# A change to a kernel

A Trainium2 kernel in Tile. Each change is traced through the code before it is run; then its result is given, and at the end why.

## The inputs

From the reference program:

~~~python
D_MODEL = 1024
BATCH = 1
SEQ = 2048
DEPTH = 1
PLE_DIM = 256
EXPAND = 2
D_MIX = EXPAND * D_MODEL
GLA_WIDTH = D_MIX // 2
GLA_HEADS = 4
GLA_KEY_WIDTH = GLA_WIDTH // 2
GLA_HEAD_K = GLA_KEY_WIDTH // GLA_HEADS
GLA_HEAD_V = GLA_WIDTH // GLA_HEADS
GLA_GATE_RANK = 16
GLA_GATE_NORMALIZER = 16.0
GLA_CHUNK = 64
SSD_WIDTH = D_MIX - GLA_WIDTH
SSD_HEAD_DIM = 64
SSD_HEADS = SSD_WIDTH // SSD_HEAD_DIM
SSD_GROUPS = 2
SSD_HEADS_PER_GROUP = SSD_HEADS // SSD_GROUPS
SSD_STATE = 128
SSD_CONV = 4
SSD_CHUNK = 64
SSD_CONV_DIM = SSD_WIDTH + 2 * SSD_GROUPS * SSD_STATE
EPS = 1e-6
SPLIT_SIZES = (GLA_KEY_WIDTH, GLA_KEY_WIDTH, GLA_WIDTH, GLA_WIDTH, GLA_GATE_RANK, SSD_WIDTH, SSD_CONV_DIM, SSD_HEADS)
D_IN_PROJ = sum(SPLIT_SIZES)
kernel_name = 'hymba_gla_ssd_hybrid_block'
_first_inputs = setup_inputs
_narrow_inputs = setup_inputs
~~~

The reference program's inputs, by name, type and shape:

~~~text
x: float32 [1, 2048, 1024]
p: float32 [1, 1, 2048, 256]
norm_w: float32 [1, 1024]
w_in: float32 [1, 1024, 5664]
gla_gate_up: float32 [1, 16, 512]
gla_gate_b: float32 [1, 512]
gla_norm_w: float32 [1, 256]
conv_w: float32 [1, 4, 1536]
conv_b: float32 [1, 1536]
dt_bias: float32 [1, 16]
a_log: float32 [1, 16]
d_skip: float32 [1, 16]
ssd_norm_w: float32 [1, 1024]
w_out: float32 [1, 2048, 1024]
w_pe: float32 [1, 256, 1024]
w_pe_gate: float32 [1, 1024, 1024]
pe_norm_w: float32 [1, 1024]
final_norm_w: float32 [1024]
~~~

## The kernel

This version passes the check below. Parts that the changes do not touch are left out, as marked.

~~~python
from contextlib import ExitStack
import concourse.bass as bass
from concourse import mybir
from concourse._compat import with_exitstack
F32 = mybir.dt.float32
F32R = mybir.dt.float32r
BF16 = mybir.dt.bfloat16
I32 = mybir.dt.int32
AF = mybir.ActivationFunctionType
ALU = mybir.AluOpType
PSUM = bass.MemoryType.PSUM
DRAM = bass.MemoryType.DRAM
P = 128
D = 1024
KT = D // P
TB = 512
NT = TB // P
EPS = 1e-6
GH = 4
SCALE_K = P ** -0.5
C_NW, C_PW, C_FW, C_SW, C_GW, C_D, C_CW, C_CB, C_DTB, C_AL = 0, 8, 16, 24, 32, 34, 42, 90, 102, 118
C_N = 134
M_ID, M_TRI, M_ONE, M_N = 0, 128, 256, 384
SB = {"tmp": 6, "wraw": 2, "whi": 4, "wlo": 4, "rb": 1, "urb": 1, "v": 2, "bc": 2, "sg": 1, "qm": 2, "km": 2, "kn": 1, "st": 2,
      "bt": 1, "ctl": 1, "xs": 1, "cb": 1, "bn": 1, "xd": 2, "xe": 1, "ec": 1, "em": 4, "sq": 1, "lrT": 1}
T_B, T_C, T_XS, T_Z, T_Q, T_K = 0, 2, 4, 12, 20, 24
@with_exitstack
def hybrid_kernel(ctx, tc, x_nat, x_t, p_t, w_t, w_n0, w_n, w_o, w_g, w_p, prm, gup, cst, out):
    nc = tc.nc
    mm = nc.tensor.matmul
    act = nc.scalar.activation
    tt = nc.vector.tensor_tensor
    stt = nc.vector.scalar_tensor_tensor
    NB = x_t.shape[0]
    const = ctx.enter_context(tc.tile_pool(name="const", bufs=1))
    state = ctx.enter_context(tc.tile_pool(name="state", bufs=1))
    big = ctx.enter_context(tc.tile_pool(name="big", bufs=1))
    wp = ctx.enter_context(tc.tile_pool(name="wp", bufs=2))
    sb = ctx.enter_context(tc.tile_pool(name="sb", bufs=2))
    sm = ctx.enter_context(tc.tile_pool(name="sm", bufs=2))
    psd = ctx.enter_context(tc.tile_pool(name="psd", bufs=4, space=PSUM))
    pss = ctx.enter_context(tc.tile_pool(name="pss", bufs=4, space=PSUM))
    dr = ctx.enter_context(tc.tile_pool(name="dr", bufs=2, space=DRAM))
    cf = const.tile([P, M_N], F32, name="cf")
    pr = const.tile([P, C_N], F32, name="pr")
    nc.sync.dma_start(out=pr, in_=prm)
    ht0 = big.tile([P, KT, TB], F32, name="ht", tag="ht")
    raw0 = wp.tile([P, 1152], F32, name="wraw", tag="wraw", bufs=SB["wraw"])
# ... lines 49 to 57 left out
    rst = const.tile([P, TB], BF16, name="rst")
    maski = const.tile([P, P], I32, name="maski")
    eps1 = const.tile([P, 1], F32, name="eps1")
    nc.vector.memset(eps1, EPS)
    eps4 = const.tile([P, 1], F32, name="eps4")
    nc.vector.memset(eps4, 4.0 * EPS)
    aneg = const.tile([P, 16], F32, name="aneg")
    act(out=aneg[:, 0:1], in_=eps1, func=AF.Exp)
    hcw = const.tile([P, 60], F32, name="hcw")
    hgw = const.tile([P, 2], F32, name="hgw")
    gst = const.tile([P, 512], F32R, name="gst")
    def late_consts():
        nc.gpsimd.memset(rst, 1.0)
        nc.gpsimd.memset(rst.rearrange("p (a b) -> p a b", b=P)[:, :, 0:1], 0.0)
        nc.vector.tensor_copy(out=maski, in_=tri)
        nc.vector.tensor_scalar_mul(out=hcw, in0=pr[:, C_CW:C_CW + 60], scalar1=0.5)
        nc.vector.tensor_scalar_mul(out=hgw, in0=pr[:, C_GW:C_GW + 2], scalar1=0.5)
        graw = sb.tile([P, 512], F32, name="graw", tag="tmp", bufs=SB["tmp"])
        nc.sync.dma_start(out=graw, in_=gup)
        nc.scalar.copy(out=gst, in_=graw)
        for r in (32, 96):
            tt(out=gst[r:r + 32], in0=graw[r:r + 32], in1=gst[r:r + 32].bitcast(F32), op=ALU.subtract)
    def first_loads():
        for k in range(4, KT):
            nc.sync.dma_start(out=ht0[:, k, :], in_=x_t[0, :, k, :])
    lrn = state.tile([P, NT, 4, 32], F32, name="lrn")
    nc.gpsimd.memset(lrn, 0.0)
    nc.gpsimd.memset(lrn[:, :, 0:2, 16:17], 1.0)
    am = state.tile([P, NT, P], F32, name="am")
    nc.gpsimd.memset(am, 0.0)
    halo = state.tile([P, 12, 3], F32, name="halo")
    gT = []
    for h in range(GH):
        t = state.tile([P, 256], F32, name=f"gT{h}")
        nc.gpsimd.memset(t, 0.0)
        gT.append(t)
    sS = []
    for g in range(2):
        t = state.tile([P, 512], F32, name=f"sS{g}")
        nc.gpsimd.memset(t, 0.0)
        sS.append(t)
    gD = []
    for h in range(GH):
        t = sm.tile([P, NT + 1], F32, name="gD", tag=f"gD{h}", bufs=2)
        nc.gpsimd.memset(t, 0.0)
        gD.append(t)
    LAST_TAGS = {KT - 4: ("qm", "km", "qm", "km"), KT - 3: ("em", "em", "em", "em")}
    plan = []
    for b in range(NB):
        def natural(src):
            plan.extend((src[i], 1152 if src is w_n0 else 1024, None) for i in range(2))
        def tseq(lst, tags=None):
            plan.extend((s, 1024, tags) for s in lst)
        def oseq(q):
            plan.extend((w_o[q, i], 1024, None) for i in range(4))
        natural(w_n0)
        if b == 0:
            natural(w_n[0])
        tseq([w_t[T_B], w_t[T_C]] + [w_t[T_XS + i] for i in range(2)])
        if b:
            natural(w_n[0])
        tseq([w_t[T_XS + i] for i in range(2, 4)])
        tseq([w_t[T_Q], w_t[T_K]])
        natural(w_n[1])
        tseq([w_t[T_Z + i] for i in range(4)])
        natural(w_n[2])
        tseq([w_t[T_Q + 1], w_t[T_K + 1]])
        tseq([w_t[T_B + 1], w_t[T_C + 1]])
        oseq(2)
        tseq([w_t[T_XS + 4 + i] for i in range(2)])
        natural(w_n[3])
        tseq([w_t[T_XS + 4 + i] for i in range(2, 4)])
        natural(w_n[4])
        tseq([w_t[T_Q + 2], w_t[T_K + 2]])
        oseq(0)
        natural(w_n[5])
        natural(w_n[6])
        tseq([w_t[T_Q + 3], w_t[T_K + 3]])
        tseq([w_t[T_Z + 4 + i] for i in range(4)])
        oseq(1)
        oseq(3)
        for i in range(8):
            if i % 4 == 0:
                tseq([w_p[i // 4]])
            tseq([w_g[i]], LAST_TAGS.get(i) if b == NB - 1 else None)
    ready = []
    cursor = [0]
    def prep_w(raw=None):
        if cursor[0] == len(plan):
            return
        src, n, tags = plan[cursor[0]]
        cursor[0] += 1
        if raw is None:
            raw = wp.tile([P, n], F32, name="wraw", tag="wraw", bufs=SB["wraw"])
# ... lines 152 to 154 left out
        for i in range(2):
            pool, th, tl = (sb, tags[2 * i], tags[2 * i + 1]) if tags else (wp, "whi", "wlo")
            hi = pool.tile([P, hn], F32R, name="whi", tag=th, bufs=SB[th])
            lo = pool.tile([P, hn], F32R, name="wlo", tag=tl, bufs=SB[tl])
            s = raw[:, i * hn:(i + 1) * hn]
            nc.scalar.copy(out=hi, in_=s)
            tt(out=lo, in0=s, in1=hi.bitcast(F32), op=ALU.subtract)
            res.append((hi, lo))
        ready.append(res)
    def take_w():
        while len(ready) < 2 and cursor[0] < len(plan):
            prep_w()
        return ready.pop(0)
    side = []
    def step():
        for g in list(side):
            try:
                next(g)
            except StopIteration:
                side.remove(g)
    def drain(g):
        while g in side:
            step()
    def dense_t(rhi, rlo, n=TB, wt=None):
        ps = psd.tile([P, TB], F32, name="psd")[:, 0:n]
        wt = wt or take_w()
        for i in range(2):
            hi, lo = wt[i]
            for kk in range(4):
                k = 4 * i + kk
                sl = slice(kk * P, (kk + 1) * P)
                mm(out=ps, lhsT=hi[:, sl], rhs=rhi(k), start=(k == 0), stop=False)
                mm(out=ps, lhsT=hi[:, sl], rhs=rlo(k), start=False, stop=False)
                mm(out=ps, lhsT=lo[:, sl], rhs=rhi(k), start=False, stop=(k == KT - 1))
        return ps
    def dense_n(n, ug):
        per = 2 if n == 256 else 1
        banks = [psd.tile([P, TB], F32, name="psd") for _ in range(NT // per)]
        outs = [banks[t // per][:, (t % per) * n:(t % per + 1) * n] for t in range(NT)]
        for i in range(2):
            wt = take_w()
            for t in range(NT):
                for kk in range(4):
                    k = 4 * i + kk
                    hi, lo = wt[kk // 2]
                    sl = slice((kk % 2) * n, (kk % 2 + 1) * n)
                    ts = slice(t * P, (t + 1) * P)
                    first = k == 0 and t % per == 0
                    last = k == KT - 1
                    mm(out=outs[t], lhsT=ug(0, k)[:, ts], rhs=hi[:, sl], start=first, stop=False,
                       skip_group_check=True)
                    mm(out=outs[t], lhsT=ug(0, k)[:, ts], rhs=lo[:, sl], start=False, stop=False,
                       skip_group_check=True)
                    mm(out=outs[t], lhsT=ug(1, k)[:, ts], rhs=hi[:, sl], start=False, stop=last,
                       skip_group_check=True)
            if i == 0:
                step()
        return banks, outs
    def rsqrt_tiny(s, n, scale, eps):
        ms = sm.tile([P, n], F32, name="ms", tag="ms")
        nc.vector.tensor_scalar(out=ms, in0=s, scalar1=scale, scalar2=eps, op0=ALU.mult, op1=ALU.add)
        y = sm.tile([P, n], F32, name="yy", tag="yy")
        sh = sm.tile([P, n], I32, name="sh", tag="sh")
# ... lines 218 to 221 left out
        q = sm.tile([P, n], F32, name="qq", tag="qq")
        c = 0.375 ** 0.5
        tt(out=q, in0=y, in1=y, op=ALU.mult)
        stt(out=q, in0=q, scalar=c, in1=ms, op0=ALU.mult, op1=ALU.mult)
        stt(out=q, in0=q, scalar=-1.25 / c, in1=q, op0=ALU.add, op1=ALU.mult)
        stt(out=y, in0=q, scalar=1.875, in1=y, op0=ALU.add, op1=ALU.mult)
        tt(out=q, in0=y, in1=y, op=ALU.mult)
        stt(out=q, in0=q, scalar=-0.5, in1=ms, op0=ALU.mult, op1=ALU.mult)
        stt(out=y, in0=q, scalar=1.5, in1=y, op0=ALU.add, op1=ALU.mult)
        return y
    def rstd_ln(ps, scale, eps_ap, n=TB, tag="rb"):
        ms = sb.tile([P, n], F32, name="rms", tag="tmp", bufs=SB["tmp"])
        act(out=ms, in_=ps, func=AF.Identity, scale=scale, bias=eps_ap)
        y = sb.tile([P, n], F32, name="rbc", tag=tag, bufs=SB[tag])
        act(out=y, in_=ms, func=AF.Ln)
        act(out=y, in_=y, func=AF.Exp, scale=-0.5)
        q = sb.tile([P, n], F32, name="rq", tag="tmp", bufs=SB["tmp"])
        act(out=q, in_=y, func=AF.Square)
        stt(out=q, in0=q, scalar=-0.5, in1=ms, op0=ALU.mult, op1=ALU.mult)
        stt(out=y, in0=q, scalar=1.5, in1=y, op0=ALU.add, op1=ALU.mult)
        return y
    def sum_bc(*parts, n=TB):
        ps = pss.tile([P, TB], F32, name="pss")[:, 0:n]
        for i, a in enumerate(parts):
            mm(out=ps, lhsT=ones, rhs=a, start=(i == 0), stop=(i == len(parts) - 1))
        return ps
    def rstd_tok(parts, scale, eps, n=TB):
        nt = n // P
        ps = pss.tile([P, TB], F32, name="pss")
        for i, a in enumerate(parts):
            for t in range(nt):
                mm(out=ps[:, t:t + 1], lhsT=a[:, t * P:(t + 1) * P], rhs=ones[:, 0:1],
                   start=(i == 0 and t == 0), stop=(i == len(parts) - 1), skip_group_check=True)
        return rsqrt_tiny(ps[:, 0:nt], nt, scale, eps)
    def bcast_tok(rs, nt=NT):
        dg = sb.tile([P, nt, P], F32, name="dg", tag="tmp", bufs=SB["tmp"])
        for t in range(nt):
            nc.vector.tensor_scalar_mul(out=dg[:, t, :], in0=ident, scalar1=rs[:, t:t + 1])
        return sum_bc(dg.rearrange("p a b -> p (a b)"), n=nt * P)
    class SumSq:
        def __init__(self, eng=None, tag="sq"):
            self.acc = None
            self.tag = tag
            self.eng = eng or nc.gpsimd
        def add(self, src, cs=slice(0, TB), last=False):
            if self.acc is None:
                self.acc = sb.tile([P, TB], F32, name="sq0", tag=self.tag, bufs=SB[self.tag])
                act(out=self.acc, in_=src, func=AF.Square)
                return
            sq = sb.tile([P, cs.stop - cs.start], F32, name="sqt", tag="tmp", bufs=SB["tmp"])
            act(out=sq, in_=src, func=AF.Square)
            if last:
                return (self.acc[:, cs], sq)
            self.eng.tensor_tensor(out=self.acc[:, cs], in0=self.acc[:, cs], in1=sq, op=ALU.add)
    def u_scale_steps(b, res):
        ss = sm.tile([P, NT], F32, name="uss", tag="uss")
        for t in range(NT):
            xn = wp.tile([P, D], F32, name="xn", tag="wraw", bufs=SB["wraw"])
# ... lines 280 to 285 left out
        ps = bcast_tok(rs)
        rb = sb.tile([P, TB], F32, name="urb", tag="urb", bufs=SB["urb"])
        nc.scalar.copy(out=rb, in_=ps)
        res.append(rb)
    def u_steps(b, rb, res, src=None):
        u = big.tile([P, 2, KT, TB], F32R, name="u", tag="u")
        res.append(u)
        for k in range(KT):
            xp = sb.tile([P, TB], F32, name="xp", tag="tmp", bufs=SB["tmp"])
            if src is None:
                nc.sync.dma_start(out=xp, in_=x_t[b, :, k, :])
            stt(out=xp, in0=xp if src is None else src[:, k, :], scalar=pr[:, C_NW + k:C_NW + k + 1], in1=rb, op0=ALU.mult, op1=ALU.mult)
            nc.scalar.copy(out=u[:, 0, k, :], in_=xp)
            eng = nc.gpsimd if src is None or k % 2 else nc.vector
            eng.tensor_tensor(out=u[:, 1, k, :], in0=xp, in1=u[:, 0, k, :].bitcast(F32), op=ALU.subtract)
            yield
    corr = []
    def halo_corr():
        w = hcw[:, 0:48].rearrange("p (c j) -> p c j", j=4)
        c = sm.tile([P, 12, 3], F32, name="corr", tag="corr", bufs=1)
        q = sm.tile([P, 12, 2], F32, name="corq", tag="corq", bufs=1)
        mul = nc.gpsimd.tensor_tensor
        mul(out=c, in0=halo, in1=w[:, :, 0:1].broadcast_to([P, 12, 3]), op=ALU.mult)
        for j in (1, 2):
            n = 3 - j
            mul(out=q[:, :, 0:n], in0=halo[:, :, j:3], in1=w[:, :, j:j + 1].broadcast_to([P, 12, n]), op=ALU.mult)
            mul(out=c[:, :, 0:n], in0=c[:, :, 0:n], in1=q[:, :, 0:n], op=ALU.add)
        corr[:] = [c]
    def conv_silu(ps, cc, dst):
        acc = sb.tile([P, TB], F32, name="acc", tag="tmp", bufs=SB["tmp"])
        w = lambda j: hcw[:, cc * 4 + j:cc * 4 + j + 1]
        act(out=acc, in_=ps, func=AF.Identity, scale=w(3), bias=hcw[:, 48 + cc:49 + cc])
        for j in (2, 1, 0):
            s = 3 - j
            stt(out=acc[:, s:TB], in0=ps[:, 0:TB - s], scalar=w(j), in1=acc[:, s:TB],
                op0=ALU.mult, op1=ALU.add)
        if corr:
            tt(out=acc[:, 0:3], in0=acc[:, 0:3], in1=corr[0][:, cc, :], op=ALU.add)
        nc.vector.tensor_copy(out=halo[:, cc, :], in_=ps[:, TB - 3:TB])
        th = sb.tile([P, TB], F32, name="th", tag="tmp", bufs=SB["tmp"])
        act(out=th, in_=acc, func=AF.Tanh)
        stt(out=dst, in0=th, scalar=1.0, in1=acc, op0=ALU.add, op1=ALU.mult)
    def lr_steps(lrT, dtr, cx):
        lps = pss.tile([P, TB], F32, name="pss")
        for t in range(NT):
            nc.tensor.transpose(out=lps[:, t * P:(t + 1) * P], in_=lrn[:, t].rearrange("p a b -> p (a b)"),
                                identity=ident)
        nc.scalar.copy(out=lrT, in_=lps)
        tt(out=lrT[64:128], in0=lps[64:128], in1=lrT[64:128].bitcast(F32), op=ALU.subtract)
        NS = NT * 16
        flat = lambda a: a.rearrange("p a b -> p (a b)")
        dtf = flat(dtr)
        wk = sb.tile([P, 5, NS], F32, name="wk", tag="tmp", bufs=SB["tmp"])
        e, r, s1, s2, po = (wk[:, i, :] for i in range(5))
        act(out=e, in_=dtf, func=AF.Abs)
        act(out=e, in_=e, func=AF.Exp, scale=-1.0)
        nc.vector.tensor_scalar_add(out=r, in0=e, scalar1=2.0)
        nc.vector.reciprocal(out=r, in_=r)
        tt(out=s1, in0=e, in1=r, op=ALU.mult)
        tt(out=s2, in0=s1, in1=s1, op=ALU.mult)
        nc.vector.tensor_scalar_mul(out=po, in0=s2, scalar1=2.0 / 17)
        for c in (15, 13, 11, 9, 7, 5, 3):
            stt(out=po, in0=po, scalar=2.0 / c, in1=s2, op0=ALU.add, op1=ALU.mult)
        stt(out=po, in0=po, scalar=2.0, in1=s1, op0=ALU.add, op1=ALU.mult)
        dt = sm.tile([P, NT, 16], F32, name="dt", tag="dt", bufs=1)
        stt(out=flat(dt), in0=dtf, scalar=0.0, in1=po, op0=ALU.max, op1=ALU.add)
        dta = sm.tile([P, NT, 16], F32, name="dta", tag="dta", bufs=1)
        tt(out=dta, in0=dt, in1=aneg.unsqueeze(1).broadcast_to([P, NT, 16]), op=ALU.mult)
        yield
        yield
        yield
        yield
        yield
        cps = pss.tile([P, TB], F32, name="pss")
        mm(out=cps[:, 0:NS], lhsT=tri, rhs=flat(dta), start=True, stop=True)
        mm(out=cps[:, NS:2 * NS], lhsT=ones, rhs=flat(dta), start=True, stop=True)
        tps = pss.tile([P, TB], F32, name="pss")
        for t in range(NT):
            mm(out=tps[0:16, t * P:(t + 1) * P], lhsT=dta[:, t, :], rhs=tri, start=True, stop=True)
        ct = sb.tile([P, TB], F32, name="ct", tag="tmp", bufs=SB["tmp"])
        nc.vector.tensor_copy(out=ct[0:16], in_=tps[0:16])
        ect = sb.tile([P, TB], F32, name="ect", tag="tmp", bufs=SB["tmp"])
        act(out=ect[0:16], in_=tps[0:16], func=AF.Exp)
        cd = dr.tile([NT, 16, P], F32, name="cd")
        nc.gpsimd.dma_start(out=cd.rearrange("t h i -> h t i"), in_=ct[0:16].rearrange("h (t i) -> h t i", i=P))
        ecd = dr.tile([NT, 16, P], F32, name="ecd")
        nc.gpsimd.dma_start(out=ecd.rearrange("t h i -> h t i"), in_=ect[0:16].rearrange("h (t i) -> h t i", i=P))
        cum = sm.tile([P, NT, 16], F32, name="cum", tag="cum", bufs=1)
        nc.vector.tensor_copy(out=flat(cum), in_=cps[:, 0:NS])
        elast = sm.tile([P, NT, 16], F32, name="elast", tag="elast", bufs=1)
        act(out=flat(elast), in_=cps[:, NS:2 * NS], func=AF.Exp)
        dte = sm.tile([P, NT, 16], F32, name="dte", tag="dte", bufs=1)
        tt(out=flat(dte), in0=cps[:, NS:2 * NS], in1=flat(cum), op=ALU.subtract)
        act(out=flat(dte), in_=flat(dte), func=AF.Exp)
        cx.update(dt=dt, cum=cum, elast=elast, dte=dte, cd=cd, ecd=ecd)
    def loga_steps(lrT, heads, bcs):
        for h in heads:
            gps = pss.tile([P, TB], F32, name="pss")
            mm(out=gps, lhsT=gst[:, h * P:(h + 1) * P], rhs=lrT, start=True, stop=True)
            e = sb.tile([P, TB], F32, name="ge", tag="tmp", bufs=SB["tmp"])
            act(out=e, in_=gps, func=AF.Abs)
            act(out=e, in_=e, func=AF.Exp, scale=-1.0)
            act(out=e, in_=e, func=AF.Ln, bias=1.0)
            stt(out=e, in0=gps, scalar=0.0, in1=e, op0=ALU.min, op1=ALU.subtract)
            bc = sb.tile([P, NT, P], F32, name="bc", tag="bc", bufs=SB["bc"])
            nc.vector.tensor_tensor_scan(out=bc.rearrange("p a b -> p (a b)"), data0=rst, data1=e,
                                         initial=0.0, op0=ALU.mult, op1=ALU.add)
            bcs[h] = bc
        yield
    def gla_decay(h, bc):
        b63 = sm.tile([P, NT], F32, name="b63", tag="b63")
        nc.vector.tensor_copy(out=b63, in_=bc[:, :, 63])
        gd = sm.tile([P, NT + 1], F32, name="gD", tag=f"gD{h}", bufs=2)
        nc.vector.tensor_copy(out=gd[:, 0:1], in_=gD[h][:, NT:NT + 1])
        tt(out=gd[:, 1:NT + 1], in0=bc[:, :, P - 1], in1=b63, op=ALU.subtract)
        gD[h] = gd
        fs = sm.tile([P, NT], F32, name="fs", tag="fs")
        tt(out=fs, in0=gd[:, 0:NT], in1=b63, op=ALU.add)
        act(out=fs, in_=fs, func=AF.Exp, scale=1.0 / 16)
        tt(out=bc, in0=bc, in1=b63.unsqueeze(2).broadcast_to([P, NT, P]), op=ALU.subtract)
        qm = sb.tile([P, NT, P], F32, name="qm", tag="qm", bufs=SB["qm"])
        km = sb.tile([P, NT, P], F32, name="km", tag="km", bufs=SB["km"])
        act(out=qm, in_=bc, func=AF.Exp, scale=1.0 / 16)
        act(out=km, in_=bc, func=AF.Exp, scale=-1.0 / 16)
        return fs, qm, km
    def gla_steps(h, v, sg, fs, qm, km, mq):
        sps = pss.tile([P, TB], F32, name="pss")
        tps = pss.tile([P, TB], F32, name="pss")
        for t in range(NT):
            mm(out=sps[:, t * P:(t + 1) * P], lhsT=km[:, t, :], rhs=qm[:, t, :], start=True, stop=True)
        nc.vector.copy_predicated(out=am, mask=maski.unsqueeze(1).broadcast_to([P, NT, P]),
                                  data=sps.rearrange("p (a b) -> p a b", b=P))
        for t in range(NT):
            nc.tensor.transpose(out=tps[:, t * P:(t + 1) * P], in_=km[:, t, :], identity=ident)
        kn = sb.tile([P, NT, P], F32, name="kn", tag="kn", bufs=SB["kn"])
        nc.scalar.copy(out=kn.rearrange("p a b -> p (a b)"), in_=tps)
        yield
        ss = sm.tile([P, NT], F32, name="gss", tag="gss")
        rs_in = []
        for i in range(2):
            ops = pss.tile([P, TB], F32, name="pss")
            ups = pss.tile([P, TB], F32, name="pss")
            rs_in.append(ops)
            for j in range(2):
                t = 2 * i + j
                cs = slice(j * 256, (j + 1) * 256)
                mm(out=ups[:, cs], lhsT=kn[:, t, :], rhs=v[:, t, :], start=True, stop=True)
                st = sb.tile([P, 256], F32, name="st", tag="st", bufs=SB["st"])
                act(out=st, in_=gT[h], func=AF.Copy, scale=fs[:, t:t + 1])
                tt(out=gT[h], in0=st, in1=ups[:, cs], op=ALU.add)
                mm(out=ops[:, cs], lhsT=am[:, t, :], rhs=v[:, t, :], start=True, stop=False)
                mm(out=ops[:, cs], lhsT=qm[:, t, :], rhs=st, start=False, stop=True)
                act(out=st, in_=ops[:, cs], func=AF.Square, accum_out=ss[:, t:t + 1])
            if i == 0:
                yield
        rs = rsqrt_tiny(ss, NT, 1.0 / 256, EPS)
        for t in range(NT):
            stt(out=sg[:, t, :], in0=rs_in[t // 2][:, (t % 2) * 256:(t % 2 + 1) * 256],
                scalar=rs[:, t:t + 1], in1=sg[:, t, :], op0=ALU.mult, op1=ALU.mult)
        yield
        for e2 in range(2):
            ps = pss.tile([P, TB], F32, name="pss")
            for t in range(NT):
                nc.tensor.transpose(out=ps[:, t * P:(t + 1) * P], in_=sg[:, t, e2 * P:(e2 + 1) * P],
                                    identity=ident)
            kt = 2 * (h % 2) + e2
            w = hgw[:, e2:e2 + 1]
            act(out=mq[:, 0, kt, :], in_=ps, func=AF.Copy, scale=w)
            stt(out=mq[:, 1, kt, :], in0=ps, scalar=w, in1=mq[:, 0, kt, :].bitcast(F32),
                op0=ALU.mult, op1=ALU.subtract)
            if e2 == 0:
                yield
    def ssd_steps(g, bt, ctl, xs, cx):
        h8 = slice(8 * g, 8 * g + 8)
        S = sS[g]
        S3 = S.rearrange("p (h c) -> p h c", c=64)
        dt, cum, elast, dte, cd, ecd = (cx[n] for n in ("dt", "cum", "elast", "dte", "cd", "ecd"))
        bps = pss.tile([P, TB], F32, name="pss")
        for t in range(NT):
            nc.tensor.transpose(out=bps[:, t * P:(t + 1) * P], in_=bt[:, t, :], identity=ident)
        bn = sb.tile([P, NT, P], F32, name="bn", tag="bn", bufs=SB["bn"])
        nc.scalar.copy(out=bn.rearrange("p a b -> p (a b)"), in_=bps)
        cps = pss.tile([P, TB], F32, name="pss")
        for t in range(NT):
            mm(out=cps[:, t * P:(t + 1) * P], lhsT=bt[:, t, :], rhs=ctl[:, t, :], start=True, stop=True)
        cb = sb.tile([P, NT, P], F32, name="cb", tag="cb", bufs=SB["cb"])
        tt(out=cb, in0=cps.rearrange("p (a b) -> p a b", b=P),
           in1=tri.unsqueeze(1).broadcast_to([P, NT, P]), op=ALU.mult)
        def make_x(t):
            xps = pss.tile([P, TB], F32, name="pss")
            for m in range(4):
                nc.tensor.transpose(out=xps[:, m * P:(m + 1) * P], in_=xs[:, m, t * P:(t + 1) * P], identity=ident)
            xd = sb.tile([P, 8, 64], F32, name="xd", tag="xd", bufs=SB["xd"])
            tt(out=xd, in0=xps.rearrange("p (h c) -> p h c", c=64),
               in1=dt[:, t, h8].unsqueeze(2).broadcast_to([P, 8, 64]), op=ALU.mult)
            xe = sb.tile([P, 8, 64], F32, name="xe", tag="xe", bufs=SB["xe"])
            nc.gpsimd.tensor_tensor(out=xe, in0=xd, in1=dte[:, t, h8].unsqueeze(2).broadcast_to([P, 8, 64]),
                                    op=ALU.mult)
            return xd, xe
        def make_m(t):
            ems = []
            for q in range(2):
                em = sb.tile([P, 4, P], F32, name="em", tag="em", bufs=SB["em"])
# ... lines 489 to 497 left out
            ec = sb.tile([P, 4, P], F32, name="ec", tag="ec", bufs=SB["ec"])
# ... lines 499 to 506 left out
        for t in range(NT):
# ... lines 508 to 510 left out
            ips = pss.tile([P, TB], F32, name="pss")
# ... lines 512 to 514 left out
            nps = pss.tile([P, TB], F32, name="pss")
            mm(out=nps, lhsT=bn[:, t, :], rhs=xe.rearrange("p h c -> p (h c)"), start=True, stop=True)
            yps = pss.tile([P, TB], F32, name="pss")
# ... lines 518 to 529 left out
            if t + 1 < NT:
                nx = make_x(t + 1)
                nm = make_m(t + 1)
                yield
    def ssd_norm_steps(g, xs, sqs, mq):
        yield
        ps = sum_bc(sqs.acc)
        y = rstd_ln(ps, 1.0 / 512, eps4)
        for m in range(4):
            stt(out=xs[:, m, :], in0=xs[:, m, :], scalar=pr[:, C_SW + 4 * g + m:C_SW + 4 * g + m + 1],
                in1=y, op0=ALU.mult, op1=ALU.mult)
            nc.scalar.copy(out=mq[:, 0, m, :], in_=xs[:, m, :])
            tt(out=mq[:, 1, m, :], in0=xs[:, m, :], in1=mq[:, 0, m, :].bitcast(F32), op=ALU.subtract)
    def final_steps(b, ht, parts, cs, deng, pool=()):
        n = cs.stop - cs.start
        if b == NB - 1:
# ... lines 546 to 548 left out
            if pool:
                yf = sb.tile([P, n], F32, name="yf", tag="urb", bufs=SB["urb"])
# ... lines 551 to 565 left out
    def new_mq():
        return big.tile([P, 2, 4, TB], F32R, name="mq", tag="mq", bufs=2)
# ... lines 568 to 572 left out
    def first_split(k):
        w = pr[:, C_NW + k:C_NW + k + 1]
        hi, lo = um[k // 4][:, 0, k % 4, :], um[k // 4][:, 1, k % 4, :]
        act(out=hi, in_=ht0[:, k, :], func=AF.Copy, scale=w)
        stt(out=lo, in0=ht0[:, k, :], scalar=w, in1=hi.bitcast(F32), op0=ALU.mult, op1=ALU.subtract)
# ... lines 578 to 583 left out
    for k in range(4, KT):
        first_split(k)
        usq[k % 2].add(ht0[:, k, :])
        if k == 5:
            prep_w()
            nc.sync.dma_start(out=cf, in_=cst)
    tt(out=usq[0].acc, in0=usq[0].acc, in1=usq[1].acc, op=ALU.add)
    with tc.high_priority():
        rn = rstd_tok((usq[0].acc,), 1.0 / D, EPS)
    def first_u_steps():
        with tc.high_priority():
            rb = bcast_tok(rn)
        act(out=aneg, in_=pr[:, C_AL:C_AL + 16], func=AF.Exp)
        nc.vector.tensor_scalar_mul(out=aneg, in0=aneg, scalar1=-1.0)
        yield from u_steps(0, rb, ures, ht0)
    pending_final = None
    for b in range(NB):
        if b:
            u = ures.pop(0)
        else:
            gu = first_u_steps()
            side.append(gu)
            step()
        ug = lambda s, k: u[:, s, k, :]
        urhi = lambda k: u[:, 0, k, :]
        urlo = lambda k: u[:, 1, k, :]
        if pending_final is not None:
            side.append(pending_final)
        cx = {}
        bcs = {}
        umg = lambda s, k: um[k // 4][:, s, k % 4, :]
        def dense_v(h):
            n = 256 if h else 288
            if b == 0 and h == 0:
                banks, outs = dense_n(n, umg)
            else:
                banks, outs = dense_n(n, ug)
            v = sb.tile([P, NT, 256], F32, name="v", tag="v", bufs=SB["v"])
            if h == 0:
                for t in range(NT):
                    if b:
                        nc.scalar.copy(out=v[:, t, :], in_=outs[t][:, 0:256])
                    else:
                        act(out=v[:, t, :], in_=outs[t][:, 0:256], func=AF.Copy, scale=rn[:, t:t + 1])
            else:
                for i in range(2):
                    nc.scalar.copy(out=v[:, 2 * i:2 * i + 2, :], in_=banks[i].rearrange("p (a b) -> p a b", b=256))
            return v, outs
        def g_unit(un=None, after=None):
            banks, outs = dense_n(256, un or ug)
            if after is not None:
                after()
            sg = sb.tile([P, NT, 256], F32, name="sg", tag="sg", bufs=SB["sg"])
            for i in range(2):
                sl = sg[:, 2 * i:2 * i + 2, :].rearrange("p a b -> p (a b)")
                src = banks[i]
                if un is not None:
                    src = sb.tile([P, TB], F32, name="gx", tag="tmp", bufs=SB["tmp"])
                    for j in range(2):
                        act(out=src[:, j * 256:(j + 1) * 256], in_=outs[2 * i + j], func=AF.Copy,
                            scale=rn[:, 2 * i + j:2 * i + j + 1])
                act(out=sl, in_=src, func=AF.Tanh, scale=0.5)
                stt(out=sl, in0=sl, scalar=1.0, in1=src, op0=ALU.add, op1=ALU.mult)
            return sg
        def gla_units(h, v, mq, sg=None):
            if sg is None:
                sg = g_unit()
                step()
            fs, qm, km = gla_decay(h, bcs[h])
            qf = qm.rearrange("p a b -> p (a b)")
            kf = km.rearrange("p a b -> p (a b)")
            ps = dense_t(urhi, urlo)
            stt(out=qf, in0=ps, scalar=SCALE_K, in1=qf, op0=ALU.mult, op1=ALU.mult)
            step()
            ps = dense_t(urhi, urlo)
            tt(out=kf, in0=ps, in1=kf, op=ALU.mult)
            step()
            gen = gla_steps(h, v, sg, fs, qm, km, mq)
            side.append(gen)
            return gen
        def ssd_units(g, before, between):
            ps = dense_t(urhi, urlo)
            bt = sb.tile([P, NT, P], F32, name="bt", tag="bt", bufs=SB["bt"])
            conv_silu(ps, 8 + g, bt.rearrange("p a b -> p (a b)"))
            step()
            ps = dense_t(urhi, urlo)
            ctl = sb.tile([P, NT, P], F32, name="ctl", tag="ctl", bufs=SB["ctl"])
            conv_silu(ps, 10 + g, ctl.rearrange("p a b -> p (a b)"))
            step()
            before()
            xs = sb.tile([P, 4, TB], F32, name="xs", tag="xs", bufs=SB["xs"])
            for m in range(4):
                ps = dense_t(urhi, urlo)
                conv_silu(ps, 4 * g + m, xs[:, m, :])
                step()
                if m == 1:
                    mid = between()
            gen = ssd_steps(g, bt, ctl, xs, cx)
            side.append(gen)
            return xs, gen, mid
        def z_units(g, xs, mq):
            sqs = SumSq()
            for m in range(4):
                ps = dense_t(urhi, urlo)
                th = sb.tile([P, TB], F32, name="zth", tag="tmp", bufs=SB["tmp"])
                act(out=th, in_=ps, func=AF.Tanh, scale=0.5)
                stt(out=th, in0=th, scalar=1.0, in1=ps, op0=ALU.add, op1=ALU.mult)
                tt(out=xs[:, m, :], in0=xs[:, m, :], in1=th, op=ALU.mult)
                sqs.add(xs[:, m, :])
                step()
            gen = ssd_norm_steps(g, xs, sqs, mq)
            side.append(gen)
            return gen
        def out_proj(ht, mq, done=None):
            for d2 in range(4):
                wt = take_w()
                for i in range(2):
                    d = 2 * d2 + i
                    ps = psd.tile([P, TB], F32, name="psd")
                    hi, lo = wt[i]
                    for k in range(4):
                        sl = slice(k * P, (k + 1) * P)
                        mm(out=ps, lhsT=hi[:, sl], rhs=mq[:, 0, k, :], start=(k == 0), stop=False)
                        mm(out=ps, lhsT=hi[:, sl], rhs=mq[:, 1, k, :], start=False, stop=False)
                        mm(out=ps, lhsT=lo[:, sl], rhs=mq[:, 0, k, :], start=False, stop=(k == 3))
                    tt(out=ht[:, d, :], in0=ht[:, d, :], in1=ps, op=ALU.add)
                    if done is not None:
                        done(d)
                step()
        v0, outs = dense_v(0)
        dtr = sm.tile([P, NT, 16], F32, name="dtr", tag="dtr", bufs=1)
        for t in range(NT):
            nc.vector.tensor_scalar_mul(out=lrn[:, t, :, 0:16],
                                        in0=outs[t][:, 256:272].unsqueeze(1).broadcast_to([P, 4, 16]),
                                        scalar1=1.0 if b else rn[:, t:t + 1])
            stt(out=dtr[:, t, :], in0=outs[t][:, 272:288], scalar=1.0 if b else rn[:, t:t + 1],
                in1=pr[:, C_DTB:C_DTB + 16], op0=ALU.mult, op1=ALU.add)
        step()
        if b == 0:
            late_consts()
            sg0 = g_unit(umg, lambda: drain(gu))
            u = ures.pop(0)
        lrT = sb.tile([P, TB], F32R, name="lrT", tag="lrT", bufs=SB["lrT"])
        ps = dense_t(urhi, urlo)
        bt0 = sb.tile([P, NT, P], F32, name="bt", tag="bt", bufs=SB["bt"])
        conv_silu(ps, 8, bt0.rearrange("p a b -> p (a b)"))
        side.append(lr_steps(lrT, dtr, cx))
        step()
        ps = dense_t(urhi, urlo)
        ctl0 = sb.tile([P, NT, P], F32, name="ctl", tag="ctl", bufs=SB["ctl"])
        conv_silu(ps, 10, ctl0.rearrange("p a b -> p (a b)"))
        step()
        xs = sb.tile([P, 4, TB], F32, name="xs", tag="xs", bufs=SB["xs"])
        for m in range(4):
            ps = dense_t(urhi, urlo)
            conv_silu(ps, m, xs[:, m, :])
            if m == 1:
                side.append(loga_steps(lrT, (0, 1), bcs))
            step()
            if m == 1 and b:
                sg0 = g_unit()
                step()
        gs = ssd_steps(0, bt0, ctl0, xs, cx)
        side.append(gs)
        if b:
            ht = big.tile([P, KT, TB], F32, name="ht", tag="ht")
            nc.sync.dma_start(out=ht, in_=x_t[b])
        else:
            ht = ht0
        mqa = new_mq()
        g0 = gla_units(0, v0, mqa, sg0)
        v1, _ = dense_v(1)
        step()
        drain(gs)
        mqc = new_mq()
        gn = z_units(0, xs, mqc)
        g1 = gla_units(1, v1, mqa)
        def mid_v2():
            drain(g1)
            r = dense_v(2)[0]
            step()
            return r
        def mid_c():
            drain(gn)
            out_proj(ht, mqc)
            side.append(loga_steps(lrT, (2, 3), bcs))
        xs, gs, v2 = ssd_units(1, mid_c, mid_v2)
        mqb = new_mq()
        halo_corr()
        g2 = gla_units(2, v2, mqb)
        out_proj(ht, mqa)
        v3, _ = dense_v(3)
        step()
        g3 = gla_units(3, v3, mqb)
        drain(gs)
        if b + 1 < NB:
            gr = u_scale_steps(b + 1, rbs)
            side.append(gr)
        mqd = new_mq()
        gn = z_units(1, xs, mqd)
        drain(g3)
        if b + 1 < NB:
# ... lines 786 to 788 left out
        if b + 1 < NB:
            gu = u_steps(b + 1, rbs.pop(), ures)
            side.append(gu)
        hw = [None, None]
        hsq = SumSq()
        def h_done(d):
            if d % 4 == 0:
                hw[d // 4] = new_mq()
            hd = ht[:, d, :]
            w = pr[:, C_PW + d:C_PW + d + 1]
            hq = hw[d // 4]
            act(out=hq[:, 0, d % 4, :], in_=hd, func=AF.Copy, scale=w)
            stt(out=hq[:, 1, d % 4, :], in0=hd, scalar=w, in1=hq[:, 0, d % 4, :].bitcast(F32),
                op0=ALU.mult, op1=ALU.subtract)
            hsq.add(hd)
        out_proj(ht, mqd, h_done)
        praw = wp.tile([P, 2 * TB], F32, name="praw", tag="wraw", bufs=SB["wraw"])
        nc.sync.dma_start(out=praw, in_=p_t[b])
        pb = sb.tile([P, 2 * TB], F32R, name="pb", tag="v", bufs=SB["v"])
        nc.scalar.copy(out=pb, in_=praw)
        pl = sb.tile([P, 2 * TB], F32R, name="pl", tag="v", bufs=SB["v"])
        tt(out=pl, in0=praw, in1=pb.bitcast(F32), op=ALU.subtract)
        yh = None
        last = b == NB - 1
        full, h0, h1 = slice(0, TB), slice(0, TB // 2), slice(TB // 2, TB)
        if last:
            jobs = [(d, full) for d in range(KT - 4)] + [(d, hf) for hf in (h0, h1) for d in range(KT - 4, KT)]
        else:
            jobs = [(d, full) for d in range(KT)]
        fsq = SumSq()
        gw = {}
        tails = []
        for d, cs in jobs:
            n = cs.stop - cs.start
            if d % 4 == 0 and cs.start == 0:
                wpe = take_w()
                pp = sb.tile([P, 4, TB], F32, name="pp", tag="xs", bufs=SB["xs"])
                for j in range(4):
                    pps = psd.tile([P, TB], F32, name="psd")
                    for k in range(2):
                        sl = slice(j * P, (j + 1) * P)
                        hi, lo = wpe[k]
                        ks = slice(k * TB, (k + 1) * TB)
                        mm(out=pps, lhsT=hi[:, sl], rhs=pb[:, ks], start=(k == 0), stop=False)
                        mm(out=pps, lhsT=hi[:, sl], rhs=pl[:, ks], start=False, stop=False)
                        mm(out=pps, lhsT=lo[:, sl], rhs=pb[:, ks], start=False, stop=(k == 1))
                    nc.scalar.copy(out=pp[:, j, :], in_=pps)
                if yh is None:
                    yh = rstd_ln(sum_bc(hsq.acc), 1.0 / D, eps1)
                step()
            if d not in gw:
                gw[d] = take_w()
            gps = dense_t(lambda k: hw[k // 4][:, 0, k % 4, cs], lambda k: hw[k // 4][:, 1, k % 4, cs], n, gw[d])
            th = sb.tile([P, n], F32, name="gth", tag="tmp", bufs=SB["tmp"])
            tt(out=th, in0=yh[:, cs], in1=gps, op=ALU.mult)
            act(out=th, in_=th, func=AF.Tanh, scale=0.5)
            stt(out=th, in0=th, scalar=1.0, in1=pp[:, d % 4, cs], op0=ALU.add, op1=ALU.mult)
            stt(out=ht[:, d, cs], in0=th, scalar=0.5, in1=ht[:, d, cs], op0=ALU.mult, op1=ALU.add)
# ... lines 847 to 861 left out
def pack(x, p, norm_w, w_in, gla_gate_up, gla_gate_b, gla_norm_w, conv_w, conv_b, dt_bias, a_log, d_skip,
# ... lines 863 to 868 left out
    T = x.shape[0]
    nb = T // TB
    f = np.float32
    def tchunk(m):
        r, n = m.shape
        return m.reshape(r // P, P, n // P, P).transpose(2, 1, 0, 3)
    def nchunk(m):
        n = m.shape[1]
        return m.reshape(2, 4, P, n).transpose(0, 2, 1, 3).reshape(2, P, 4 * n)
# ... lines 878 to 895 left out
    def cols(a, n):
        return np.asarray(a).reshape(n, P).T
# ... lines 898 to 911 left out
_ORDER = ["x_nat", "x_t", "p_t", "w_t", "w_n0", "w_n", "w_o", "w_g", "w_p", "prm", "gup", "cst"]
def kernel(**inputs):
# ... lines 914 to 920 left out
    for name in _ORDER:
        a = packed[name]
        arrays[name] = a
        args.append(nc.dram_tensor(name, a.shape, mybir.dt.from_np(a.dtype), kind="ExternalInput").ap())
    nb = packed["x_t"].shape[0]
    args.append(nc.dram_tensor("out_t", (nb, P, KT, TB), F32, kind="ExternalOutput").ap())
# ... lines 927 to 932 left out
~~~

## The check

Each version is built for the chip and then run in the instruction-level simulator with its race detector on. The run must end, and the outputs must be finite and agree with the reference within bounds. A version can fail by a data race, a semaphore race, a deadlock, NaN or inf, wrong values, a read of memory that it has not written, or a refusal by the build. The simulator fills memory that was never written with NaN and refuses most reads of bytes that still belong to an earlier tile. Tile gives a tile its slot at its first write; tiles of one tag take their slots in the order in which the code first writes them, while other ready work may be reordered; a deadlock over slots is found when the kernel is built.

## Change 1, to the kernel above

~~~diff
--- before.py
+++ after.py
@@ -21,8 +21,8 @@
 C_NW, C_PW, C_FW, C_SW, C_GW, C_D, C_CW, C_CB, C_DTB, C_AL = 0, 8, 16, 24, 32, 34, 42, 90, 102, 118
 C_N = 134
 M_ID, M_TRI, M_ONE, M_N = 0, 128, 256, 384
-SB = {"tmp": 6, "wraw": 2, "whi": 4, "wlo": 4, "rb": 1, "urb": 1, "v": 2, "bc": 2, "sg": 1, "qm": 2, "km": 2, "kn": 1, "st": 2,
-      "bt": 1, "ctl": 1, "xs": 1, "cb": 1, "bn": 1, "xd": 2, "xe": 1, "ec": 1, "em": 4, "sq": 1, "lrT": 1}
+SB = {"tmp": 6, "wraw": 2, "whi": 4, "wlo": 4, "rb": 1, "urb": 1, "v": 1, "amh": 1, "bc": 2, "sg": 1, "qm": 2, "km": 2, "kn": 1, "st": 2,
+      "bt": 1, "ctl": 1, "xs": 1, "cb": 1, "bn": 1, "xd": 2, "xe": 1, "ec": 1, "em": 3, "sq": 1, "lrT": 1}
 T_B, T_C, T_XS, T_Z, T_Q, T_K = 0, 2, 4, 12, 20, 24
 @with_exitstack
 def hybrid_kernel(ctx, tc, x_nat, x_t, p_t, w_t, w_n0, w_n, w_o, w_g, w_p, prm, gup, cst, out):
@@ -80,11 +80,6 @@
     def first_loads():
         for k in range(4, KT):
             nc.sync.dma_start(out=ht0[:, k, :], in_=x_t[0, :, k, :])
-    lrn = state.tile([P, NT, 4, 32], F32, name="lrn")
-    nc.gpsimd.memset(lrn, 0.0)
-    nc.gpsimd.memset(lrn[:, :, 0:2, 16:17], 1.0)
-    am = state.tile([P, NT, P], F32, name="am")
-    nc.gpsimd.memset(am, 0.0)
     halo = state.tile([P, 12, 3], F32, name="halo")
     gT = []
     for h in range(GH):
@@ -117,11 +112,10 @@
         if b:
             natural(w_n[0])
         tseq([w_t[T_XS + i] for i in range(2, 4)])
-        tseq([w_t[T_Q], w_t[T_K]])
+        tseq([w_t[T_Q], w_t[T_K], w_t[T_Q + 1], w_t[T_K + 1]])
+        tseq([w_t[T_Z + i] for i in range(4)])
         natural(w_n[1])
-        tseq([w_t[T_Z + i] for i in range(4)])
         natural(w_n[2])
-        tseq([w_t[T_Q + 1], w_t[T_K + 1]])
         tseq([w_t[T_B + 1], w_t[T_C + 1]])
         oseq(2)
         tseq([w_t[T_XS + 4 + i] for i in range(2)])
@@ -325,7 +319,7 @@
         th = sb.tile([P, TB], F32, name="th", tag="tmp", bufs=SB["tmp"])
         act(out=th, in_=acc, func=AF.Tanh)
         stt(out=dst, in0=th, scalar=1.0, in1=acc, op0=ALU.add, op1=ALU.mult)
-    def lr_steps(lrT, dtr, cx):
+    def lr_steps(lrn, lrT, dtr, cx):
         lps = pss.tile([P, TB], F32, name="pss")
         for t in range(NT):
             nc.tensor.transpose(out=lps[:, t * P:(t + 1) * P], in_=lrn[:, t].rearrange("p a b -> p (a b)"),
@@ -408,17 +402,28 @@
         act(out=qm, in_=bc, func=AF.Exp, scale=1.0 / 16)
         act(out=km, in_=bc, func=AF.Exp, scale=-1.0 / 16)
         return fs, qm, km
+    def split3(ps, a, v, t, stop):
+        mm(out=ps, lhsT=a[:, 0, t, :], rhs=v[:, 0, t, :], start=True, stop=False)
+        mm(out=ps, lhsT=a[:, 0, t, :], rhs=v[:, 1, t, :], start=False, stop=False)
+        mm(out=ps, lhsT=a[:, 1, t, :], rhs=v[:, 0, t, :], start=False, stop=stop)
     def gla_steps(h, v, sg, fs, qm, km, mq):
         sps = pss.tile([P, TB], F32, name="pss")
         tps = pss.tile([P, TB], F32, name="pss")
         for t in range(NT):
             mm(out=sps[:, t * P:(t + 1) * P], lhsT=km[:, t, :], rhs=qm[:, t, :], start=True, stop=True)
+        am = sb.tile([P, NT, P], F32, name="am", tag="tmp", bufs=SB["tmp"])
+        nc.gpsimd.memset(am, 0.0)
         nc.vector.copy_predicated(out=am, mask=maski.unsqueeze(1).broadcast_to([P, NT, P]),
                                   data=sps.rearrange("p (a b) -> p a b", b=P))
+        amh = sb.tile([P, 2, NT, P], F32R, name="amh", tag="amh", bufs=SB["amh"])
+        nc.scalar.copy(out=amh[:, 0], in_=am)
+        tt(out=amh[:, 1], in0=am, in1=amh[:, 0].bitcast(F32), op=ALU.subtract)
         for t in range(NT):
             nc.tensor.transpose(out=tps[:, t * P:(t + 1) * P], in_=km[:, t, :], identity=ident)
-        kn = sb.tile([P, NT, P], F32, name="kn", tag="kn", bufs=SB["kn"])
-        nc.scalar.copy(out=kn.rearrange("p a b -> p (a b)"), in_=tps)
+        kn = sb.tile([P, 2, NT, P], F32R, name="kn", tag="kn", bufs=SB["kn"])
+        tp3 = tps.rearrange("p (a b) -> p a b", b=P)
+        nc.scalar.copy(out=kn[:, 0], in_=tp3)
+        tt(out=kn[:, 1], in0=tp3, in1=kn[:, 0].bitcast(F32), op=ALU.subtract)
         yield
         ss = sm.tile([P, NT], F32, name="gss", tag="gss")
         rs_in = []
@@ -429,11 +434,11 @@
             for j in range(2):
                 t = 2 * i + j
                 cs = slice(j * 256, (j + 1) * 256)
-                mm(out=ups[:, cs], lhsT=kn[:, t, :], rhs=v[:, t, :], start=True, stop=True)
+                split3(ups[:, cs], kn, v, t, True)
                 st = sb.tile([P, 256], F32, name="st", tag="st", bufs=SB["st"])
                 act(out=st, in_=gT[h], func=AF.Copy, scale=fs[:, t:t + 1])
                 tt(out=gT[h], in0=st, in1=ups[:, cs], op=ALU.add)
-                mm(out=ops[:, cs], lhsT=am[:, t, :], rhs=v[:, t, :], start=True, stop=False)
+                split3(ops[:, cs], amh, v, t, False)
                 mm(out=ops[:, cs], lhsT=qm[:, t, :], rhs=st, start=False, stop=True)
                 act(out=st, in_=ops[:, cs], func=AF.Square, accum_out=ss[:, t:t + 1])
             if i == 0:
@@ -618,16 +623,20 @@
                 banks, outs = dense_n(n, umg)
             else:
                 banks, outs = dense_n(n, ug)
-            v = sb.tile([P, NT, 256], F32, name="v", tag="v", bufs=SB["v"])
+            v = sb.tile([P, 2, NT, 256], F32R, name="v", tag="v", bufs=SB["v"])
             if h == 0:
                 for t in range(NT):
-                    if b:
-                        nc.scalar.copy(out=v[:, t, :], in_=outs[t][:, 0:256])
-                    else:
-                        act(out=v[:, t, :], in_=outs[t][:, 0:256], func=AF.Copy, scale=rn[:, t:t + 1])
+                    r = 1.0 if b else rn[:, t:t + 1]
+                    ps = outs[t][:, 0:256]
+                    act(out=v[:, 0, t, :], in_=ps, func=AF.Copy, scale=r)
+                    stt(out=v[:, 1, t, :], in0=ps, scalar=r, in1=v[:, 0, t, :].bitcast(F32),
+                        op0=ALU.mult, op1=ALU.subtract)
             else:
                 for i in range(2):
-                    nc.scalar.copy(out=v[:, 2 * i:2 * i + 2, :], in_=banks[i].rearrange("p (a b) -> p a b", b=256))
+                    ps = banks[i].rearrange("p (a b) -> p a b", b=256)
+                    hi = v[:, 0, 2 * i:2 * i + 2, :]
+                    nc.scalar.copy(out=hi, in_=ps)
+                    tt(out=v[:, 1, 2 * i:2 * i + 2, :], in0=ps, in1=hi.bitcast(F32), op=ALU.subtract)
             return v, outs
         def g_unit(un=None, after=None):
             banks, outs = dense_n(256, un or ug)
@@ -645,10 +654,7 @@
                 act(out=sl, in_=src, func=AF.Tanh, scale=0.5)
                 stt(out=sl, in0=sl, scalar=1.0, in1=src, op0=ALU.add, op1=ALU.mult)
             return sg
-        def gla_units(h, v, mq, sg=None):
-            if sg is None:
-                sg = g_unit()
-                step()
+        def qk_units(h):
             fs, qm, km = gla_decay(h, bcs[h])
             qf = qm.rearrange("p a b -> p (a b)")
             kf = km.rearrange("p a b -> p (a b)")
@@ -658,7 +664,12 @@
             ps = dense_t(urhi, urlo)
             tt(out=kf, in0=ps, in1=kf, op=ALU.mult)
             step()
-            gen = gla_steps(h, v, sg, fs, qm, km, mq)
+            return fs, qm, km
+        def gla_units(h, v, mq, sg=None, fqk=None):
+            if sg is None:
+                sg = g_unit()
+                step()
+            gen = gla_steps(h, v, sg, *(fqk or qk_units(h)), mq)
             side.append(gen)
             return gen
         def ssd_units(g, before, between):
@@ -710,6 +721,9 @@
                     if done is not None:
                         done(d)
                 step()
+        lrn = sb.tile([P, NT, 4, 32], F32, name="lrn", tag="tmp", bufs=SB["tmp"])
+        nc.gpsimd.memset(lrn, 0.0)
+        nc.gpsimd.memset(lrn[:, :, 0:2, 16:17], 1.0)
         v0, outs = dense_v(0)
         dtr = sm.tile([P, NT, 16], F32, name="dtr", tag="dtr", bufs=1)
         for t in range(NT):
@@ -727,7 +741,7 @@
         ps = dense_t(urhi, urlo)
         bt0 = sb.tile([P, NT, P], F32, name="bt", tag="bt", bufs=SB["bt"])
         conv_silu(ps, 8, bt0.rearrange("p a b -> p (a b)"))
-        side.append(lr_steps(lrT, dtr, cx))
+        side.append(lr_steps(lrn, lrT, dtr, cx))
         step()
         ps = dense_t(urhi, urlo)
         ctl0 = sb.tile([P, NT, P], F32, name="ctl", tag="ctl", bufs=SB["ctl"])
@@ -752,12 +766,13 @@
             ht = ht0
         mqa = new_mq()
         g0 = gla_units(0, v0, mqa, sg0)
-        v1, _ = dense_v(1)
-        step()
+        fqk = qk_units(1)
         drain(gs)
         mqc = new_mq()
         gn = z_units(0, xs, mqc)
-        g1 = gla_units(1, v1, mqa)
+        v1, _ = dense_v(1)
+        step()
+        g1 = gla_units(1, v1, mqa, None, fqk)
         def mid_v2():
             drain(g1)
             r = dense_v(2)[0]
@@ -804,9 +819,9 @@
         out_proj(ht, mqd, h_done)
         praw = wp.tile([P, 2 * TB], F32, name="praw", tag="wraw", bufs=SB["wraw"])
         nc.sync.dma_start(out=praw, in_=p_t[b])
-        pb = sb.tile([P, 2 * TB], F32R, name="pb", tag="v", bufs=SB["v"])
+        pbl = sb.tile([P, 2, 2 * TB], F32R, name="pbl", tag="v", bufs=SB["v"])
+        pb, pl = pbl[:, 0], pbl[:, 1]
         nc.scalar.copy(out=pb, in_=praw)
-        pl = sb.tile([P, 2 * TB], F32R, name="pl", tag="v", bufs=SB["v"])
         tt(out=pl, in0=praw, in1=pb.bitcast(F32), op=ALU.subtract)
         yh = None
         last = b == NB - 1
~~~

### Trace

1. The hunks, in order.
- `SB`: "v" 2→1, new "amh" 1, "em" 4→3.
- The state tiles `lrn` and `am` go.
- `plan`: Q1 and K1 move ahead of Z0–3, and `w_n[1]` now follows Z.
- `lr_steps` takes `lrn` as an argument.
- `gla_steps`: `am` moves to tag "tmp"; new hi/lo pairs `amh` and `kn`; `split3` uses three F32R matmuls.
- `dense_v`: `v` becomes a pair [P, 2, NT, 256].
- `gla_units` is split into `qk_units` and the rest.
- `lrn` becomes a "tmp" tile per block b.
- Block order: `qk_units(1)`, z, `dense_v(1)`, g1.
- `pb` and `pl` become halves of `pbl`, tag "v".

2. Space, per partition. "v" was 2 × 4 KiB and is now 1 × 8 KiB. "amh" adds 4 KiB and `kn` adds 2 KiB. `lrn` and `am` give back 2 KiB each, and "em" gives back one 2 KiB slot. The net growth is zero, so a refusal for lack of room has no ground here.

3. Do the weights still match their consumers? The plan gives Q0, K0, Q1, K1, Z0–3, n[1], n[2]. The code takes Q0 and K0 in `gla_units(0, ...)`, Q1 and K1 in `fqk = qk_units(1)`, four in `z_units`, then `dense_v(1)` and `g_unit`. In `gla_units` the gate is still taken before `qk_units(h)` is evaluated for h = 2 and 3, which fits n[4], Q2, K2. The pairing holds.

4. `v` with one slot: are v0's readers emitted before v1's first write? `g0` reads `v` in its second and third `next`. `qk_units(1)` calls `step()` twice and `z_units` four times, so those reads precede `dense_v(1)`. For v2, `drain(g1)` comes first. For v3, `out_proj(ht, mqa)` makes four steps after `g2` is appended. For `pbl`, `drain(g3)` precedes. One slot is enough, and the single "sg" slot is also free in time: `g0` finishes on its fifth `next`, before g1's gate.

5. `lrn` bytes: both gpsimd memsets come before `dense_v(0)`, then columns 0:16 are written per t, and `lr_steps` transposes. Column 16 of groups 0 and 1 stays 1.0 and the rest zero, as before. `am` is zeroed by `nc.gpsimd.memset(am, 0.0)` before `copy_predicated` fills the masked places, so neither tile is read unwritten.

6. Operands. `split3` uses F32R on both sides, and each lo is the source minus `bitcast(F32)` of its hi. Each two-tensor Vector instruction has at most one PSUM input (`ps`, `tp3`), within the Trainium skill's PSUM limit of one tensor input from PSUM. GpSimd only writes SBUF. In `ops`, `split3(..., False)` starts the group and the `qm`/`st` matmul closes it. For j = 1 the start clears the bank's written bits, but the j = 0 group in columns 0–255 is already complete in code order. Values should agree.

7. "em" with three slots in `ssd_steps`: `make_m(t)` creates two tiles, and the next pair is made by `nm = make_m(t + 1)` at the end of trip t. The reads are in left-out lines, so nothing is claimed about them.

8. Who else uses "em"? `LAST_TAGS` holds `KT - 3: ("em", "em", "em", "em")`, which is i = 5, and is used when `b == NB - 1`, that is b = 3 (2048/512 = 4 blocks). In `prep_w` the loop over i of 2 takes `th, tl = tags[2 * i], tags[2 * i + 1]`, so one weight makes four tiles: hi0, lo0, hi1, lo1, with `bufs=SB[th]` or `bufs=SB[tl]`, both 3.

9. When is one released? The last block's jobs are d = 0–3 full, then (4,h0), (5,h0), (6,h0), (7,h0), (4,h1), (5,h1) and so on. `gw[d] = take_w()` runs only `if d not in gw`, so the same four tiles serve (5,h0) and (5,h1). hi0, lo0 and hi1 are therefore all read by (5,h1). But (5,h0) reads lo1 through `mm(out=ps, lhsT=lo[:, sl], rhs=rhi(k), ...)` for k = 4–7.

10. Could the scheduler escape by running (5,h1)'s matmuls early? They need a fifth "psd" bank after (4,h0), (5,h0), (6,h0), (7,h0), (4,h1).
- (5,h0)'s bank cannot be released, as its group waits for lo1.
- `th` of (5,h0), tag "tmp", is first written by `tt(out=th, in0=yh[:, cs], in1=gps, ...)` from that bank, and "tmp" tiles are first written in code order. So `th` of (6,h0), (7,h0) and (4,h1) cannot be written, and their banks stay unread.
- Only (4,h0)'s bank is freed, and (4,h1) takes it.

All four banks are then held and (5,h1) gets none. In any case hi1 also needs the k = 4–7 matmuls of both halves. The cycle is lo1 → release of an "em" tile → (5,h1) → a bank → (6,h0)'s `th` → (5,h0)'s `th` → lo1.

11. Do the left-out lines matter? Those in `prep_w` set up the load and `res`; the tile calls and tags are printed. Those after the `ht` update come after the printed reads and cannot remove them. With four slots the four tiles fit exactly, so the cycle exists only at three.

12. Weighing: order, space, operands and initial contents close. The one certain fault is the four "em" tiles held together by weight i = 5 of the last block in a ring of three. It depends on no timing, so the forecast is that the build finds a slot deadlock before any value is computed.

Verdict before the run: it deadlocks (chance of passing: 3 in 100).

### Result

The version deadlocked.

~~~text
DeadlockException: Deadlock detected!
Tile wlo_17600 (needed by I-17602, InstTensorTensor from kernel.py::155) is waiting for a slot of tag 'em' of pool 'sb' (bufs=3); all of that tag's slots are held by whi_17595, whi_17599, wlo_17596.
Tile psd_17806 (needed by I-17807, InstMatmult from kernel.py::180) is waiting for a slot of tag 'psd' (without tag= or offset=, a tile's tag is its name) of pool 'psd' (bufs=4); all of that tag's slots are held by psd_17646, psd_17689, psd_17722, psd_17754.
If the tiles on a line above must be live at the same time, raise bufs= for their tag or give some of them another tag.
  line 942, in kernel: with tile.TileContext(nc) as tc:
~~~

## Trying a fix

Step 8 found it. The message's first line is its `lo1`: wlo_17600 waits while whi_17595, wlo_17596 and whi_17599 hold the three "em" slots. The "psd" line, with psd_17806 waiting, is step 10's four held banks. One of weight 5's four tiles needs another tag.

~~~diff
--- before.py
+++ after.py
@@ -97,5 +97,5 @@
         nc.gpsimd.memset(t, 0.0)
         gD.append(t)
-    LAST_TAGS = {KT - 4: ("qm", "km", "qm", "km"), KT - 3: ("em", "em", "em", "em")}
+    LAST_TAGS = {KT - 4: ("qm", "km", "qm", "km"), KT - 3: ("em", "em", "em", "amh")}
     plan = []
     for b in range(NB):
~~~

Weight 5 now holds three "em" slots and the one "amh" slot. By the end of `drain(g3)` the last `amh` reads are emitted, before this weight is prepared, and no later printed line uses that tag. The [P, 512] tile needs 2 KiB of a 4 KiB slot, so space does not grow, whereas a fourth "em" slot would add 2 KiB. The remaining risks are left-out users of "em" and a value fault hidden by the failed build. Chance of passing: 88 in 100.

The patched version passed the check.

The patch cures the fault. The pass confirms that weight 5's four tiles fit with the fourth in "amh", and that no fault behind the deadlock fails the check; the version was not run on a chip. "needs another tag" is too strong: a fourth "em" slot would be another way if there were room for it, which is untested. The psd line names no job, so tying it to step 10 is inference. No part of the change is given up, and the `KT - 4` entry already fits its two-slot tags.

## Why change 1 failed

The rule, from the code and the message: for each tag, there must be at least as many slots as tiles of that tag that must be live together, borrowed uses of the tag included. `if d not in gw` keeps one set of four tiles for both halves of the job list, so none of the three holders is free before (5,h1). Before the change, the four "em" slots protected the table entry.

On a chip. The build stops while the instructions are being ordered, so no program exists and nothing reaches a chip.

The trace in hindsight. The forecast was right. Steps 8 to 10 decided it: four tiles counted against three slots, held across both halves by `gw`, with the "psd" ring closing the cycle. Recounted, the net space change is 4 + 2 − 2 − 2 − 2 = 0 KiB, and the last block is b = 3. Step 7 met left-out lines in `make_m` and claimed nothing. The patched version passes with three "em" slots there, and with the lines that steps 2 to 6 weighed left unchanged, which supports their closings.

To carry over. When a change lowers the slot count of a tag, look for every other place that borrows the tag by name, such as a table of tags for late weights, and count how many of its tiles must be live at once until the last reuse.
